# State-space lane rework: a single lane with interleaved preparation, mirrored phase tables, a hoisted input matrix, and PSUM bank sharing for the dense matmuls

A Trainium2 kernel in Tile, reviewed for correctness before it was run.

## The reference

~~~python
import math
import jax, jax.numpy as jnp
from jax import lax
import numpy as np
D_MODEL = 2048
BATCH = 1
SEQ = 512
DEPTH = 1
N_META = 16
MIX_WIDTH = D_MODEL
SSM_WIDTH = MIX_WIDTH // 2
ATTN_WIDTH = MIX_WIDTH - SSM_WIDTH
SSM_GROUP_CH = 16
SSM_GROUPS = SSM_WIDTH // SSM_GROUP_CH
SSM_STATE = 64
ATTN_HEAD_DIM = 64
ATTN_HEADS = ATTN_WIDTH // ATTN_HEAD_DIM
Q_BLOCK = 128
D_FF = (11 * D_MODEL) // 4
CONV_W = 3
IN_PROJ = SSM_WIDTH + 3 * ATTN_WIDTH
RMS_EPS = 1e-6
DT_MIN = 1e-3
DT_MAX = 1e-1
kernel_name = "hymba_s5_stickbreak_convffn"
def rmsnorm(x, g):
    xf = x.astype(jnp.float32)
    y = xf * lax.rsqrt(jnp.mean(xf * xf, axis=-1, keepdims=True) + RMS_EPS)
    return (y * g.astype(jnp.float32)).astype(x.dtype)
def _complex_scan_combine(e1, e2):
    a1r, a1i, b1r, b1i = e1
    a2r, a2i, b2r, b2i = e2
    ar = a2r * a1r - a2i * a1i
    ai = a2r * a1i + a2i * a1r
    br = a2r * b1r - a2i * b1i + b2r
    bi = a2r * b1i + a2i * b1r + b2i
    return (ar, ai, br, bi)
def s5_mixer(u, lam_re, lam_im, log_dt, b_re, b_im, c_re, c_im, d_skip, w_glu, b_glu):
    f32 = jnp.float32
    bsz, L, _ = u.shape
    uf = u.astype(f32).reshape(bsz, L, SSM_GROUPS, SSM_GROUP_CH)
    lr = jnp.minimum(lam_re.astype(f32), -1e-4)
    li = lam_im.astype(f32)
    delta = jnp.exp(log_dt.astype(f32))[:, None]
    mag = jnp.exp(lr * delta)
    ar = mag * jnp.cos(li * delta)
    ai = mag * jnp.sin(li * delta)
    den = lr * lr + li * li
    nr = ar - 1.0
    ni = ai
    fr = (nr * lr + ni * li) / den
    fi = (ni * lr - nr * li) / den
    brf = b_re.astype(f32)
    bif = b_im.astype(f32)
    bbar_r = fr[..., None] * brf - fi[..., None] * bif
    bbar_i = fr[..., None] * bif + fi[..., None] * brf
    bu_r = jnp.einsum('blgh,gph->blgp', uf, bbar_r)
    bu_i = jnp.einsum('blgh,gph->blgp', uf, bbar_i)
    a_r = jnp.broadcast_to(ar[None, None], (1, L, SSM_GROUPS, SSM_STATE))
    a_i = jnp.broadcast_to(ai[None, None], (1, L, SSM_GROUPS, SSM_STATE))
    _, _, h_r, h_i = lax.associative_scan(_complex_scan_combine, (a_r, a_i, bu_r, bu_i), axis=1)
    y = (jnp.einsum('blgp,ghp->blgh', h_r, c_re.astype(f32))
         - jnp.einsum('blgp,ghp->blgh', h_i, c_im.astype(f32))
         + d_skip.astype(f32) * uf)
    y = jax.nn.gelu(y.reshape(bsz, L, SSM_WIDTH))
    y = y * jax.nn.sigmoid(y @ w_glu.astype(f32) + b_glu.astype(f32))
    return y.astype(u.dtype)
def _stick_breaking_block(q_blk, qpos, k, v, kpos):
    scale = 1.0 / math.sqrt(ATTN_HEAD_DIM)
    z = jnp.einsum('bqhd,bkhd->bhqk', q_blk, k).astype(jnp.float32) * scale
    valid = (kpos[None, :] < qpos[:, None])[None, None]
    log_keep = jnp.where(valid, jax.nn.log_sigmoid(-z), 0.0)
    suffix = lax.cumsum(log_keep, axis=3, reverse=True) - log_keep
    w = jnp.where(valid, jnp.exp(jax.nn.log_sigmoid(z) + suffix), 0.0)
    return jnp.einsum('bhqk,bkhd->bqhd', w.astype(v.dtype), v)
def stick_breaking_attention(q, k, v):
    bsz, L, H, Dh = q.shape
    kpos = jnp.arange(L, dtype=jnp.int32)
    out_meta = _stick_breaking_block(q[:, :N_META], jnp.arange(N_META, dtype=jnp.int32), k, v, kpos)
    n_real = L - N_META
    nb = n_real // Q_BLOCK
    qb = q[:, N_META:].reshape(bsz, nb, Q_BLOCK, H, Dh).transpose(1, 0, 2, 3, 4)
    qpos = (N_META + jnp.arange(n_real, dtype=jnp.int32)).reshape(nb, Q_BLOCK)
    out = lax.map(lambda a: _stick_breaking_block(a[0], a[1], k, v, kpos), (qb, qpos))
    out = out.transpose(1, 0, 2, 3, 4).reshape(bsz, n_real, H, Dh)
    return jnp.concatenate([out_meta, out], axis=1)
def causal_depthwise_conv(x, w, b):
    c = x.shape[-1]
    y = lax.conv_general_dilated(x, w[:, None, :], window_strides=(1,), padding=[(CONV_W - 1, 0)],
                                 dimension_numbers=('NWC', 'WIO', 'NWC'), feature_group_count=c)
    return y + b
def setup_inputs(seed: int = 0) -> dict:
    key = jax.random.key(seed)
    ks = jax.random.split(key, 24)
    f32 = jnp.float32
    n = lambda k, s, sc: jax.random.normal(k, s, f32) * sc
    x = n(ks[0], (BATCH, SEQ, D_MODEL), 1.0)
    meta_tokens = n(ks[1], (N_META, D_MODEL), 1.0)
    norm_mix_g = 1.0 + n(ks[2], (DEPTH, D_MODEL), 0.02)
    w_in = n(ks[3], (DEPTH, D_MODEL, IN_PROJ), D_MODEL ** -0.5)
    ssm_lambda_re = -0.5 + n(ks[4], (DEPTH, SSM_GROUPS, SSM_STATE), 0.01)
    ssm_lambda_im = jnp.broadcast_to(jnp.pi * jnp.arange(SSM_STATE, dtype=f32),
                                     (DEPTH, SSM_GROUPS, SSM_STATE)) + 0.0
    ssm_log_dt = jax.random.uniform(ks[5], (DEPTH, SSM_GROUPS), f32,
                                    math.log(DT_MIN), math.log(DT_MAX))
    b_scale = (2.0 * SSM_GROUP_CH) ** -0.5
    ssm_b_re = n(ks[6], (DEPTH, SSM_GROUPS, SSM_STATE, SSM_GROUP_CH), b_scale)
    ssm_b_im = n(ks[7], (DEPTH, SSM_GROUPS, SSM_STATE, SSM_GROUP_CH), b_scale)
    c_scale = (2.0 * SSM_STATE) ** -0.5
    ssm_c_re = n(ks[8], (DEPTH, SSM_GROUPS, SSM_GROUP_CH, SSM_STATE), c_scale)
    ssm_c_im = n(ks[9], (DEPTH, SSM_GROUPS, SSM_GROUP_CH, SSM_STATE), c_scale)
    ssm_d = n(ks[10], (DEPTH, SSM_GROUPS, SSM_GROUP_CH), 1.0)
    w_glu = n(ks[11], (DEPTH, SSM_WIDTH, SSM_WIDTH), SSM_WIDTH ** -0.5)
    b_glu = n(ks[12], (DEPTH, SSM_WIDTH), 0.01)
    g_ssm_out = 1.0 + n(ks[13], (DEPTH, SSM_WIDTH), 0.02)
    g_attn_out = 1.0 + n(ks[14], (DEPTH, ATTN_WIDTH), 0.02)
    w_out = n(ks[15], (DEPTH, MIX_WIDTH, D_MODEL), MIX_WIDTH ** -0.5)
    norm_ffn_g = 1.0 + n(ks[16], (DEPTH, D_MODEL), 0.02)
    w_up = n(ks[17], (DEPTH, D_MODEL, 2 * D_FF), D_MODEL ** -0.5)
    conv_w = n(ks[18], (DEPTH, CONV_W, 2 * D_FF), CONV_W ** -0.5)
    conv_b = n(ks[19], (DEPTH, 2 * D_FF), 0.01)
    w_down = n(ks[20], (DEPTH, D_FF, D_MODEL), D_FF ** -0.5)
    norm_final_g = 1.0 + n(ks[21], (D_MODEL,), 0.02)
    return {"x": x, "meta_tokens": meta_tokens, "norm_mix_g": norm_mix_g, "w_in": w_in,
            "ssm_lambda_re": ssm_lambda_re, "ssm_lambda_im": ssm_lambda_im, "ssm_log_dt": ssm_log_dt,
            "ssm_b_re": ssm_b_re, "ssm_b_im": ssm_b_im, "ssm_c_re": ssm_c_re, "ssm_c_im": ssm_c_im,
            "ssm_d": ssm_d, "w_glu": w_glu, "b_glu": b_glu, "g_ssm_out": g_ssm_out,
            "g_attn_out": g_attn_out, "w_out": w_out, "norm_ffn_g": norm_ffn_g, "w_up": w_up,
            "conv_w": conv_w, "conv_b": conv_b, "w_down": w_down, "norm_final_g": norm_final_g}
def reference(x, meta_tokens, norm_mix_g, w_in, ssm_lambda_re, ssm_lambda_im, ssm_log_dt,
              ssm_b_re, ssm_b_im, ssm_c_re, ssm_c_im, ssm_d, w_glu, b_glu, g_ssm_out,
              g_attn_out, w_out, norm_ffn_g, w_up, conv_w, conv_b, w_down, norm_final_g):
    bsz = x.shape[0]
    meta = jnp.broadcast_to(meta_tokens[None].astype(x.dtype), (bsz, N_META, D_MODEL))
    h = jnp.concatenate([meta, x], axis=1)
    L = h.shape[1]
    for i in range(DEPTH):
        hn = rmsnorm(h, norm_mix_g[i])
        proj = hn @ w_in[i]
        u = proj[..., :SSM_WIDTH]
        q, k, v = jnp.split(proj[..., SSM_WIDTH:], 3, axis=-1)
        q = q.reshape(bsz, L, ATTN_HEADS, ATTN_HEAD_DIM)
        k = k.reshape(bsz, L, ATTN_HEADS, ATTN_HEAD_DIM)
        v = v.reshape(bsz, L, ATTN_HEADS, ATTN_HEAD_DIM)
        y_ssm = s5_mixer(u, ssm_lambda_re[i], ssm_lambda_im[i], ssm_log_dt[i], ssm_b_re[i],
                         ssm_b_im[i], ssm_c_re[i], ssm_c_im[i], ssm_d[i], w_glu[i], b_glu[i])
        y_attn = stick_breaking_attention(q, k, v).reshape(bsz, L, ATTN_WIDTH)
        mixed = jnp.concatenate([rmsnorm(y_ssm, g_ssm_out[i]), rmsnorm(y_attn, g_attn_out[i])], axis=-1)
        h = h + mixed @ w_out[i]
        hn = rmsnorm(h, norm_ffn_g[i])
        up = causal_depthwise_conv(hn @ w_up[i], conv_w[i], conv_b[i])
        gate, val = jnp.split(up, 2, axis=-1)
        h = h + (jax.nn.silu(gate) * val) @ w_down[i]
    out = rmsnorm(h, norm_final_g)
    return out[:, N_META:]
_first_inputs = setup_inputs
def setup_inputs(seed=0):
    import zlib
    import numpy as np
    out = dict(_first_inputs(seed))
    spreads = {}
    factors = {'norm_mix_g': 3.185,
     'ssm_lambda_re': 64.0,
     'b_glu': 22.515,
     'g_ssm_out': 15.001,
     'g_attn_out': 15.589,
     'norm_ffn_g': 5.153,
     'conv_b': 8.0,
     'norm_final_g': 7.627,
     'ssm_b_re': 2.865,
     'ssm_b_im': 2.913,
     'ssm_c_re': 2.896,
     'ssm_c_im': 2.869}
    for name, (base, spread) in spreads.items():
        noise = np.random.default_rng([zlib.crc32(name.encode()), seed]).standard_normal(out[name].shape)
        drawn = base * np.exp(spread * noise) if base else spread * noise
        out[name] = __import__('jax').numpy.asarray(drawn.astype(out[name].dtype))
    for name, factor in factors.items():
        out[name] = (out[name] * factor).astype(out[name].dtype)
    return out
_narrow_inputs = setup_inputs
def setup_inputs(seed=0):
    out = dict(_narrow_inputs(seed))
    wider = {'ssm_lambda_re': 12.0,
     'g_ssm_out': 3.55,
     'g_attn_out': 3.55,
     'conv_b': 3.72,
     'norm_final_g': 3.11}
    for name, times in wider.items():
        mean = out[name].mean()
        out[name] = (mean + times * (out[name] - mean)).astype(out[name].dtype)
    return out
_drawn_inputs = setup_inputs
def setup_inputs(seed=0):
    import zlib
    import numpy as np
    out = dict(_drawn_inputs(seed))
    spreads = {}
    factors = {'ssm_lambda_re': 200.0,
     'ssm_lambda_im': 26.816,
     'ssm_log_dt': 23.952,
     'ssm_b_re': 8.0,
     'ssm_b_im': 8.0,
     'ssm_c_re': 8.0,
     'ssm_c_im': 8.0}
    for name, (base, spread) in spreads.items():
        noise = np.random.default_rng([zlib.crc32(name.encode()), seed]).standard_normal(out[name].shape)
        drawn = base * np.exp(spread * noise) if base else spread * noise
        out[name] = __import__('jax').numpy.asarray(drawn.astype(out[name].dtype))
    for name, factor in factors.items():
        out[name] = (out[name] * factor).astype(out[name].dtype)
    return out
~~~

## The kernel before

This version passed the check below.

Parts that the change does not touch are left out, as marked.

~~~python
import math
from contextlib import ExitStack
import numpy as np
import concourse.bass as bass
import concourse.tile as tile
from concourse import mybir
from concourse._compat import with_exitstack
F32 = mybir.dt.float32
F32R = mybir.dt.float32r
BF16 = mybir.dt.bfloat16
I32 = mybir.dt.int32
U32 = mybir.dt.uint32
AF = mybir.ActivationFunctionType
ALU = mybir.AluOpType
PSUM = bass.MemoryType.PSUM
DRAM = bass.MemoryType.DRAM
P = 128
D = 2048
NM = 16
SEQ = 512
L = NM + SEQ
T0 = 14
LT = L - T0
KT = D // P
DFF = 5632
NF = DFF // P
EPS = 1e-6
NC4 = L // 4
NEG = -1.0e30
PERIOD = 1750.0
PERATT = 1350.0
HOLD = True
D0 = 7
YLAG = 2
LAGS = (2, 4, 6)
V_GMIX, V_GSSM, V_GATT, V_GFFN, V_GFIN, V_BGLU, V_CB = 0, 16, 24, 32, 48, 64, 72
V_CW = V_CB + 2 * NF
V_N = V_CW + 6 * NF
ORD = [o for p in range(8) for o in (p, p + 8)]
PROD = ("11", "s1", "s2", "s4", "s3", "12", "22")
NEEDS = {"11": ("11",), "s1": ("s1",), "s2": (), "s4": ("12",), "s3": ("s3",), "12": ("12",), "22": ("22",)}
BLOCKS = {"11": ("11",), "12": ("12",), "22": ("22",), "s1": ("21", "22"), "s3": ("21", "11")}
SUMS = {"s2": ("s1", "11"), "s4": ("s2", "12")}
READS = {x: [n for n in SUMS if x in SUMS[n]] + ["split"] for x in PROD}
ND = 6
def build(tc, io, nslots=67, manual=True):
    nc = tc.nc
    ctx = ExitStack()
    with ctx:
        if manual:
            ctx.enter_context(tc.manual_schedule())
        cst = ctx.enter_context(tc.tile_pool(name="cst", bufs=1))
        wp = ctx.enter_context(tc.tile_pool(name="wp", bufs=3))
        sl = ctx.enter_context(tc.tile_pool(name="sl", bufs=nslots))
        psd = ctx.enter_context(tc.tile_pool(name="psd", bufs=3, space=PSUM))
        psz = ctx.enter_context(tc.tile_pool(name="psz", bufs=3, space=PSUM))
        psy = ctx.enter_context(tc.tile_pool(name="psy", bufs=2, space=PSUM))
        dram = ctx.enter_context(tc.tile_pool(name="dram", bufs=1, space=DRAM))
        phase = [None, None]
        def open_phase(name):
# ... lines 61 to 63 left out
            if name:
                phase[1] = tc.tile_pool(name=name, bufs=2)
                phase[0] = phase[1].__enter__()
        def small(shape, tag, dt=F32, bufs=1):
            uid[0] += 1
            return phase[0].tile(list(shape), dt, tag=tag, bufs=bufs, name=f"{tag}_{uid[0]}")
        V, S, G, PE = nc.vector, nc.scalar, nc.gpsimd, nc.tensor
        uid = [0]
        def slot(shape, dt=F32):
            uid[0] += 1
            return sl.tile(list(shape), dt, tag="s", name=f"s{uid[0]}")
        table = [None]
        def act(out, in_, func, **kw):
            if func in (AF.Exp, AF.Ln):
                if table[0] != "explog":
                    S.preload_act_table_set("natural_log_exp_and_others")
                table[0] = "explog"
            elif func not in (AF.Abs, AF.Square, AF.Copy, AF.Identity):
                table[0] = func
            S.activation(out, in_, func, **kw)
        def tt(e, out, a, b, op):
            e.tensor_tensor(out, a, b, op=op)
        def mul(e, out, a, b):
# ... lines 87 to 89 left out
        def sub(e, out, a, b):
            e.tensor_tensor(out, a, b, op=ALU.subtract)
        vec = cst.tile([P, V_N], F32, name="vec")
        def vcol(off, j):
            return vec[:, off + j : off + j + 1]
        consts = cst.tile([P, 2, P], F32, name="consts")
        ident = consts[:, 0, :]
        ones = consts[:, 1, :]
        identb = cst.tile([P, P], BF16, name="identb")
        mask0 = cst.tile([P, P], BF16, name="mask0")
        mask = cst.tile([P, P], BF16, name="mask")
        mask5 = cst.tile([64, 16], F32, name="mask5")
        steady = cst.tile([P, L], F32, name="steady")
        epsc = cst.tile([P, 1], F32, name="epsc")
# ... lines 104 to 134 left out
        def fetch(i):
            if not i < len(plan) or i in done or i in wraw:
                return
            if isinstance(plan[i], tuple):
                f, n = plan[i]
                g = group.setdefault(f, {})
                for blk in NEEDS[n]:
                    if blk in g:
                        continue
                    if blk[0] == "1":
                        g[blk] = wp.tile([P, 8, P], F32, tag="raw", name=f"wu{f}_{blk}")
                    elif blk == "s1":
                        g[blk] = phase[0].tile([P, 8, P], F32, tag="S", bufs=3, name=f"wu{f}_{blk}")
                    else:
                        g[blk] = phase[0].tile([P, 8, P], F32, tag="raw2", bufs=2, name=f"wu{f}_{blk}")
# ... lines 150 to 158 left out
            raw = wp.tile([P, 8, P], F32, tag="raw", name=f"wr{i}")
# ... lines 160 to 162 left out
        def prep(i):
# ... lines 164 to 170 left out
            def total(a, b):
                uid[0] += 1
                t = phase[0].tile([P, 8, P], F32, tag="S", bufs=3, name=f"S{uid[0]}")
# ... lines 174 to 188 left out
        def split_hi(i):
# ... lines 190 to 194 left out
            hi = wp.tile([P, 8, P], F32R, tag="whi", name=f"wh{i}")
# ... lines 196 to 198 left out
        def split_lo(i):
# ... lines 200 to 207 left out
            else:
                raw = wraw.pop(i)
                n = plan[i].shape[1]
            hi = whi_of.pop(i)
            lo = wp.tile([P, 8, P], F32R, tag="wlo", name=f"wl{i}")
            for r in [slice(0, 3), slice(3, 8)] if i == 0 else [slice(0, n)]:
                sub(V, lo[:, r], raw[:, r], hi[:, r].bitcast(F32))
            wsp[i] = (hi, lo)
        def split_w(i):
            if i < len(plan) and i not in done and i not in wsp:
                if i in resident:
                    fetch(i)
# ... lines 220 to 222 left out
                    for x in range(2):
                        hi, lo = slot([P, 4, P], F32R), slot([P, 4, P], F32R)
                        S.copy(hi, raw[:, 4 * x : 4 * x + 4, :])
                        sub(V, lo, raw[:, 4 * x : 4 * x + 4, :], hi.bitcast(F32))
                        for y in range(4):
                            parts[0].append(hi[:, y, :])
                            parts[1].append(lo[:, y, :])
                    wsp[i] = parts
                    return
                split_lo(i)
        def next_w():
# ... lines 234 to 237 left out
            return wsp.pop(i)
        def ahead():
            split_w(pos[0] + 1)
            fetch(pos[0] + 2)
            fetch(pos[0] + 3)
        lanes = []
        credit = [0.0]
        period = [PERIOD]
        hold = [False]
        def step():
            for g in list(lanes[0]):
                if next(g, "end") == "end":
                    lanes[0].remove(g)
            if not lanes[0]:
                lanes.pop(0)
        def pulse(ns):
            if hold[0]:
                return
            credit[0] += ns
            while credit[0] >= period[0]:
                credit[0] -= period[0]
                if lanes:
                    step()
        def drain():
            while lanes:
                step()
        def mm3(ps, whi, wlo, xhi, xlo, start, stop, **kw):
            PE.matmul(ps, whi, xhi, start=start, stop=False, **kw)
            PE.matmul(ps, whi, xlo, start=False, stop=False, **kw)
            PE.matmul(ps, wlo, xhi, start=False, stop=stop, **kw)
        def bank(shape, pool=psd, tag="d"):
            uid[0] += 1
            return pool.tile(list(shape), F32, tag=tag, name=f"{tag}{uid[0]}")
        def dense(kts, halves, evac, mid=None):
            n = len(kts)
            pss = [bank([P, b - a]) for a, b in halves]
            for k in range(0, n, 8):
                w = next_w()
                for i, (a, b) in enumerate(halves):
                    for j in range(8):
                        xh, xl = kts[k + j]
                        mm3(pss[i], w[0][:, j, :], w[1][:, j, :], xh[:, a:b], xl[:, a:b], k + j == 0, k + j == n - 1)
                        if j < 7:
                            pulse(1.4 * (b - a))
                    if i == 0:
                        ahead()
                    if mid:
                        mid(k, i)
                    if k + 8 >= n:
                        evac(pss[i], a, b)
        def rms(*args, **kw):
            for _ in rms_steps(*args, **kw):
                pass
        def rms_steps(out, acc, parts, width, pool=(psy, "y"), last=()):
            n = range(len(parts))
            v, y, t = [[slot([P, 264])[:, : b - a] for a, b in parts] for _ in range(3)]
            for i, (a, b) in enumerate(parts):
                ps = bank([P, b - a], *pool)
                PE.matmul(ps, ones, acc[:, a:b], start=True, stop=not last)
                for x in last:
                    PE.matmul(ps, ones, x, start=False, stop=x is last[-1])
                act(t[i], ps, AF.Ln, bias=epsc, scale=1.0 / width)
                V.tensor_scalar(v[i], ps, 1.0 / width, EPS, op0=ALU.mult, op1=ALU.add)
                ps = None
            yield
            for i in n:
                act(y[i], t[i], AF.Exp, scale=-0.5)
            yield
            for i in n:
# ... lines 307 to 309 left out
            yield
            for i, (a, b) in enumerate(parts):
                V.scalar_tensor_tensor(out[:, a:b], t[i], 1.5, y[i], op0=ALU.add, op1=ALU.mult)
        def rstd_tile():
            uid[0] += 1
            return cst.tile([P, 528], F32, tag="rstd", bufs=2, name=f"rstd{uid[0]}")
        def acc_square(acc, first, x, n):
            if first:
                act(acc[:, :n], x, AF.Square)
            else:
                q = slot([P, 528])
                act(q[:, :n], x, AF.Square)
                add(G, acc[:, :n], acc[:, :n], q[:, :n])
        def split(x, g=None, n=528):
            hi = slot([P, n], F32R)
            lo = slot([P, n], F32R)
            if g is None:
                S.copy(hi, x)
                sub(V, lo, x, hi.bitcast(F32))
            else:
                S.mul(hi, x, g)
                V.scalar_tensor_tensor(lo, x, g, hi.bitcast(F32), op0=ALU.mult, op1=ALU.subtract)
            return hi, lo
        def ssm_params(sp):
            e = V
            prm = small([P, 3, 32], "prm")
            nc.scalar.dma_start(prm, io["prm"])
            bb = slot([P, 32, 16])
            bi = slot([P, 32, 16])
            cc = slot([P, 32, 16])
            ci = slot([P, 32, 16])
            for t, n in ((bb, "b_re"), (bi, "b_im"), (cc, "c_re"), (ci, "c_im")):
                nc.scalar.dma_start(t, io[n])
            dsk = small([P, 32], "dsk")
            nc.scalar.dma_start(dsk, io["dsk"])
            def new():
# ... lines 346 to 361 left out
            MAGIC = 12582912.0
            def rint(a, scale):
                r = ts(a, scale, ALU.mult, MAGIC, ALU.add)
                return ts(r, MAGIC, ALU.subtract)
# ... lines 366 to 379 left out
            M, A, SU = ALU.mult, ALU.add, ALU.subtract
# ... lines 381 to 413 left out
            e2 = ts(m2, 4.0, ALU.is_equal)
            ca = t2(e0, e2, SU)
            p1 = ts(m, 1.0, ALU.is_equal)
            m1 = ts(m, -1.0, ALU.is_equal)
            cb = t2(p1, m1, SU)
            yield
            ph = small([P, 2, 32], "ph")
            x1 = t2(ca, cs, M)
            x2 = t2(cb, sn, M)
            e.tensor_tensor(ph[:, 0, :], x1, x2, op=SU)
            x1 = t2(ca, sn, M)
            x2 = t2(cb, cs, M)
            e.tensor_tensor(ph[:, 1, :], x1, x2, op=A)
            AK = small([P, 2, 5, 32], "AK")
            sp["AK"] = AK
            G.memset(AK[:, 0, 0, :], 1.0)
            G.memset(AK[:, 1, 0, :], 0.0)
            e.tensor_tensor(AK[:, 0, 1, :], mag, ph[:, 0, :], op=M)
            e.tensor_tensor(AK[:, 1, 1, :], mag, ph[:, 1, :], op=M)
            yield
            ar, ai = AK[:, 0, 1, :], AK[:, 1, 1, :]
            nr = ts(ar, 1.0, SU)
            den = t2(t2(lr, lr, M), t2(li, li, M), A)
            rden = new()
            V.reciprocal(rden, den)
            yield
            ff = small([P, 2, 32], "ff")
            x1 = t2(t2(nr, lr, M), t2(ai, li, M), A)
            e.tensor_tensor(ff[:, 0, :], x1, rden, op=M)
            x1 = t2(t2(ai, lr, M), t2(nr, li, M), SU)
            e.tensor_tensor(ff[:, 1, :], x1, rden, op=M)
            m2 = t2(mag, mag, M)
            mag4 = small([P, 32], "mag4")
            e.tensor_tensor(mag4, m2, m2, op=M)
            sp["mag4"] = mag4
            def cmul_small(o, a, b):
                t1 = small([P, 2, 32], "c1", bufs=2)
                t2_ = small([P, 2, 32], "c2", bufs=2)
                mul(e, t1, a[:, 0:1, :].to_broadcast([P, 2, 32]), b)
                mul(e, t2_, a[:, 1:2, :].to_broadcast([P, 2, 32]), b)
                sub(e, o[:, 0, :], t1[:, 0, :], t2_[:, 1, :])
                add(e, o[:, 1, :], t1[:, 1, :], t2_[:, 0, :])
            yield
            cmul_small(AK[:, :, 2, :], AK[:, :, 1, :], AK[:, :, 1, :])
            cmul_small(AK[:, :, 3, :], AK[:, :, 2, :], AK[:, :, 1, :])
            yield
            cmul_small(AK[:, :, 4, :], AK[:, :, 2, :], AK[:, :, 2, :])
            def newc():
                return small([P, 2, 32], "cw", bufs=11)
            def csq(a):
                o = newc()
                cmul_small(o, a, a)
                return o
            yield
            w1 = csq(csq(ph))
            yield
            w2 = csq(w1)
            w4 = csq(w2)
            yield
            w8 = csq(w4)
            yield
            w12 = newc()
            cmul_small(w12, w8, w4)
            w24 = csq(w12)
            yield
            w48 = csq(w24)
            w96 = csq(w48)
            def table(name, n, w, pw):
                tb = small([P, n, 32], name + "r"), small([P, n, 32], name + "i")
                G.memset(tb[0][:, 0, :], 1.0)
                G.memset(tb[1][:, 0, :], 0.0)
                for c in range(2):
                    e.tensor_copy(tb[c][:, 1, :], w[:, c, :])
                k = 2
                for ws in pw:
                    yield
                    m = min(k, n - k)
                    t1 = slot([P, 8, 32])
                    t2_ = slot([P, 8, 32])
                    for c in range(2):
                        w0 = ws[:, c : c + 1, :].to_broadcast([P, m, 32])
                        w1_ = ws[:, 1 - c : 2 - c, :].to_broadcast([P, m, 32])
                        mul(e, t1[:, :m], tb[0][:, 0:m], w0)
                        mul(e, t2_[:, :m], tb[1][:, 0:m], w1_)
                        tt(e, tb[c][:, k : k + m], t1[:, :m], t2_[:, :m], SU if c == 0 else A)
                    k += m
                yield
                t1 = slot([P, n, 32])
                t2_ = slot([P, n, 32])
                mul(e, t1, tb[0], tb[0])
                mul(e, t2_, tb[1], tb[1])
                add(e, t1, t1, t2_)
                e.tensor_scalar(t1, t1, -0.5, 1.5, op0=M, op1=A)
                mul(e, tb[0], tb[0], t1)
                mul(e, tb[1], tb[1], t1)
                return tb
            AR = small([P, 2, 4, 32], "AR")
            for k in range(4):
                e.tensor_copy(AR[:, :, k, :], AK[:, :, 4 - k, :])
            sp["AR"] = AR
            yield
            sp["P0"] = yield from table("P0", 12, w1, (w2, w4, w8))
            yield
            sp["P1"] = yield from table("P1", 11, w12, (w24, w48, w96))
            sp["b"] = (bb, bi)
            sp["c"] = (cc, ci)
            sp["f"] = ff
            sp["dsk"] = dsk
            PB = [slot([P, 4, P]) for _ in range(2)]
            HB = [slot([P, 4, P]) for _ in range(4)]
            BB = [slot([P, 4, P]) for _ in range(2)]
            TB = slot([P, 4, P])
            for t in PB + HB + BB + [TB]:
                G.memset(t, 0.0)
            sp["PB"], sp["HB"], sp["BB"], sp["TB"] = PB, (HB[:2], HB[2:]), BB, TB
            yield
        udram = dram.tile([8, 4, 32, 4, NC4], F32, name="udram")
        ydram = dram.tile([8, 4, 32, 4, NC4], F32, name="ydram")
        uready, pready, mstage = [0], [0], [0]
        SP, BT = {}, {}
        def ssm_lane_a():
            open_phase("ssm")
            yield from ssm_params(SP)
            for j in range(8):
                yield from ssm_prep(j, SP)
        def ssm_lane_b():
            for j in range(8):
                while pready[0] <= j or uready[0] <= j:
                    yield
                for _ in range(0 if j else D0):
                    yield
                yield from ssm_main(j, SP)
            open_phase(None)
        def ssm_prep(j, sp):
            q0 = 4 * j
            qs = slice(q0, q0 + 4)
            P0, P1 = sp["P0"], sp["P1"]
            BT[j] = bt = {}
            E = [slot([P, 4, NC4]) for _ in range(2)]
            def outer(t, ax):
                return t[:, :, qs].rearrange("p n q -> p q n").unsqueeze(ax).to_broadcast([P, 4, 11, 12])
            def v4(t):
                return t.rearrange("p q (a b) -> p q a b", b=12)
            for c, e in ((0, V), (1, G)):
                ta, tb = slot([P, 4, NC4]), slot([P, 4, NC4])
                mul(e, v4(ta), outer(P1[0], 3), outer(P0[c], 2))
                mul(e, v4(tb), outer(P1[1], 3), outer(P0[1 - c], 2))
                tt(e, E[c], ta, tb, ALU.subtract if c == 0 else ALU.add)
            yield
            Dk = slot([P, 4, NC4])
            S.copy(Dk[:, :, 1:], sp["mag4"][:, qs].unsqueeze(2).to_broadcast([P, 4, NC4 - 1]))
            G.memset(Dk[:, :, 0:1], 0.0)
            halves = [slice(0, 64), slice(64, 128)]
            def cplx(a, b, outs, shape):
                for c in range(2):
                    t = [small([P, 256], "x", bufs=4) for i in range(2)]
                    n = int(np.prod(shape))
                    t = [x[:, :n].rearrange("p (s q h) -> p s q h", q=4, h=16) for x in t]
                    mul(G, t[0], a[0], b[c])
                    mul(G, t[1], a[1], b[1 - c])
                    for hf, r in enumerate(halves):
                        tt(G, outs[c][hf], t[0][r], t[1][r], ALU.subtract if c == 0 else ALU.add)
            bbar = [small([P, 4, 16], "bb", bufs=4) for c in range(2)]
            one = lambda t: t.unsqueeze(1)
            cplx(
                [one(sp["f"][:, c, qs].unsqueeze(2).to_broadcast([P, 4, 16])) for c in range(2)],
                [one(sp["b"][c][:, qs, :]) for c in range(2)],
                [[one(bbar[c][r]) for r in halves] for c in range(2)],
                (1, 4, 16),
            )
            yield
            full = [P, 4, 4, 16]
            def blk(t):
                return [
                    t[64 * x : 64 * x + 64].rearrange("p q (s i h) -> p s q i h", s=4, i=2)[:, :, :, x, :] for x in range(2)
                ]
            PB, HB, BB, TB = sp["PB"], sp["HB"][j % 2], sp["BB"], sp["TB"]
            while mstage[0] < j:
                yield
            rep = lambda t: t.unsqueeze(1).to_broadcast(full)
            cplx(
                [sp["AR"][:, c, :, qs].unsqueeze(3).to_broadcast(full) for c in range(2)],
                [rep(bbar[c]) for c in range(2)],
                [blk(PB[c]) for c in range(2)],
                (4, 4, 16),
            )
            yield
            cplx(
                [sp["AK"][:, c, 0:4, qs].unsqueeze(3).to_broadcast(full) for c in range(2)],
                [rep(sp["c"][c][:, qs, :]) for c in range(2)],
                [blk(HB[c]) for c in range(2)],
                (4, 4, 16),
            )
            for c in range(2):
                for x, r in enumerate(halves):
                    act(
                        blk(BB[c])[x], bbar[c][r].unsqueeze(1).to_broadcast([64, 4, 4, 16]), AF.Copy, scale=1.0 - 2.0 * c
                    )
            pready[0] = j + 1
            bt.update(E=E, Dk=Dk, HB=HB)
            yield
        def ssm_main(j, sp):
            q0 = 4 * j
            bt = BT.pop(j)
            E, Dk, HB = bt["E"], bt["Dk"], bt["HB"]
            PB, BB, TB = sp["PB"], sp["BB"], sp["TB"]
            GT = []
            for c in range(2):
                ps = bank([P, 4, P], psz, "z")
                for q in range(4):
                    PE.transpose(ps[:, q, :], PB[c][:, q, :], ident)
                g = slot([P, 4, P])
                S.copy(g, ps)
                GT.append(g)
            U = slot([P, 4, NC4])
            nc.sync.dma_start(U, udram[j].rearrange("s x q c -> (s x) q c"))
            ps = bank([P, 4, P], psz, "z")
            for q in range(4):
                for c in range(2):
                    PE.matmul(
                        ps[:, q, :], BB[c][:, q, :], HB[c][:, q, :],
                        start=q == 0 and c == 0, stop=q == 3 and c == 1, skip_group_check=True,
                    )
            for s in range(4):
                r = slice(32 * s, 32 * s + 32)
                S.copy(TB[r, :, 32 * s :], ps[r, :, 0 : P - 32 * s])
            for q in range(4):
                V.scalar_tensor_tensor(
                    TB[:, q, :], ident, sp["dsk"][:, q0 + q : q0 + q + 1], TB[:, q, :], op0=ALU.mult, op1=ALU.add
                )
            mstage[0] = j + 1
            yield
            Vc = [slot([P, 4, NC4]) for _ in range(2)]
            for c in range(2):
                for x in range(2):
                    ps = bank([P, 2, NC4], psz, "z")
                    for q in range(2):
                        PE.matmul(
                            ps[:, q, :], GT[c][:, 2 * x + q, :], U[:, 2 * x + q, :],
                            start=q == 0, stop=q == 1, skip_group_check=True,
                        )
                    act(Vc[c][:, 2 * x : 2 * x + 2, :], ps, AF.Copy, scale=1.0 - 2.0 * c)
            yield
            t = [slot([P, 4, NC4]) for _ in range(4)]
            mul(V, t[0], Vc[0], E[0])
            mul(V, t[1], Vc[1], E[1])
            yield
            mul(V, t[2], Vc[1], E[0])
            mul(V, t[3], Vc[0], E[1])
            yield
            sub(V, Vc[0], t[0], t[1])
            add(V, Vc[1], t[2], t[3])
            yield
            W = [slot([P, 4, NC4]) for _ in range(2)]
            for c in range(2):
                V.tensor_tensor_scan(
                    W[c].rearrange("p q c -> p (q c)"),
                    Dk.rearrange("p q c -> p (q c)"),
                    Vc[c].rearrange("p q c -> p (q c)"),
                    0.0,
                    op0=ALU.mult,
                    op1=ALU.add,
                )
            yield
            n1 = NC4 - 1
            t = [slot([P, 4, NC4]) for _ in range(4)]
            mul(V, t[0], W[0], E[0])
            mul(V, t[1], W[1], E[1])
            yield
            mul(V, t[2], W[1], E[0])
            mul(V, t[3], W[0], E[1])
            yield
            St = [slot([P, 4, NC4]) for _ in range(2)]
            for c in range(2):
                V.memset(St[c][:, :, 0:1], 0.0)
            add(V, St[0][:, :, 1:], t[0][:, :, :n1], t[1][:, :, :n1])
            sub(V, St[1][:, :, 1:], t[2][:, :, :n1], t[3][:, :, :n1])
            for _ in range(YLAG):
                yield
            Y = slot([P, 4, NC4])
            for x in range(2):
                ps = bank([P, 2, NC4], psz, "z")
                for q in range(2):
                    qq = 2 * x + q
                    PE.matmul(ps[:, q, :], TB[:, qq, :], U[:, qq, :], start=q == 0, stop=False, skip_group_check=True)
                    PE.matmul(ps[:, q, :], HB[0][:, qq, :], St[0][:, qq, :], start=False, stop=False, skip_group_check=True)
                    PE.matmul(ps[:, q, :], HB[1][:, qq, :], St[1][:, qq, :], start=False, stop=q == 1, skip_group_check=True)
                act(Y[:, 2 * x : 2 * x + 2, :], ps, AF.Gelu_apprx_tanh)
            nc.sync.dma_start(ydram[j].rearrange("t x q c -> (t x) q c"), Y)
            yield
        qkv = dram.tile([3, 8, P, L], F32, name="qkv")
        QT, KTS, VT = 0, 1, 2
        qkv_ready = [0]
        yatt = [None] * 8
        ydone = dram.tile([8, P, LT], F32, name="ydone")
        def at_tile(n, m):
            return small([P, 528], "at", bufs=6)[:n, :m]
        class Unit:
            def __init__(self, u):
                self.u = u
                self.ks, self.qs, self.vts = [], [], []
                self.st, self.yps = {}, {}
            def load(self, what):
                return_ = []
                for p in range(2):
                    t = slot([P, L])
                    a = 12 if what == QT else 0
                    nc.sync.dma_start(t[:, a:], qkv[what, 2 * self.u + p, :, a:])
                    return_.append(t)
                return return_
            def prep(self):
# ... lines 725 to 727 left out
                for t in kf:
                    self.ks.append(split(t))
                vf = self.load(VT)
                yield
                for p in range(2):
                    dct = {}
                    for nm, base, n in (("A", 13, 244), ("B", 257, 256), ("T", 512, 16)):
                        if nm == "T":
                            hl = [small([P, 4, 16], "qt", F32R, bufs=8) for x in range(2)]
                            for x in hl:
                                G.memset(x.bitcast(U32), 0)
# ... lines 739 to 745 left out
                        for i in range(2):
                            r = slice(64 * i, 64 * i + 64)
                            S.copy(hl[0][r, h0 + i, :], qf[p][r, base : base + n])
                            sub(V, hl[1][r, h0 + i, :], qf[p][r, base : base + n], hl[0][r, h0 + i, :].bitcast(F32))
                        dct[nm] = (hl[0], hl[1], base)
                    self.qs.append(dct)
                    yield
                for v in vf:
                    vt = slot([P, 4, P])
                    vt4 = small([16, P], "vt4", bufs=4)
                    ps = bank([P, 4, P], psz, "z")
                    for t in range(4):
                        PE.transpose(ps[:, t, :], v[:, P * t : P * t + P], ident)
                    S.copy(vt, ps)
                    ps = bank([16, P], psz, "z")
                    PE.transpose(ps, v[:, 512:528], ident)
                    S.copy(vt4, ps)
                    self.vts.append((vt, vt4))
                for p in range(2):
                    yatt[2 * self.u + p] = slot([P, LT])
# ... lines 766 to 863 left out
            def stage_c(self, it):
                y = yatt[2 * self.u : 2 * self.u + 2]
                if it is None:
# ... lines 867 to 877 left out
                    for p in range(2):
# ... lines 879 to 883 left out
                        if self.u < 3:
                            nc.sync.dma_start(ydone[j], y[p])
                            yatt[j] = None
                    return
# ... lines 888 to 892 left out
                for x in self.items[:-1]:
                    if x in self.st and x[0] == j and x[1][-1] <= hs[-1]:
                        w = self.st.pop(x)
                        for g, hd in enumerate((0, 2, 1, 3) if j == 0 else x[1]):
                            ws[hd] = w[:, (j + 1) * g : (j + 1) * (g + 1), :]
                if hs[0] < 2:
                    self.yps[j] = bank([P, 2, n], psy, "y")
                yp = self.yps[j]
                for p in sorted({hd // 2 for hd in ws}):
                    for t in range(j + 1):
                        for i in range(2):
                            PE.matmul(
                                yp[64 * i : 64 * i + 64, p, :], self.vts[p][0][:, t, 64 * i : 64 * i + 64], ws[2 * p + i][:, t, :],
                                start=t == 0 and p == 0, stop=t == j, skip_group_check=True,
                            )
                if hs[-1] == 3:
# ... lines 909 to 913 left out
        def att_lane():
# ... lines 915 to 922 left out
            for u in range(4):
                while qkv_ready[0] <= u:
                    yield
                un = Unit(u)
# ... lines 927 to 930 left out
                for it in un.items:
                    un.stage_a(it)
                    for lag, f in ((A2, un.stage_a2), (B, un.stage_b), (C, un.stage_c)):
                        todo.setdefault(now + lag, []).append((f, it))
                    for _ in range(2):
                        due()
                        now += 1
                        yield
            while todo:
                due()
                now += 1
                yield
            for j in range(6):
                yatt[j] = slot([P, LT])
                nc.sync.dma_start(yatt[j], ydone[j])
            yield
            for j in (6, 7, 0, 1, 2, 3, 4, 5):
                ya[j] = split(yatt[j], vcol(V_GATT, j), LT)
                if j % 2:
                    yield
            open_phase("ffn")
        lanes.append([ssm_lane_a(), ssm_lane_b()])
        lanes.append([att_lane()])
        HF = [(0, 264), (264, 528)]
        HQ = [(12, 270), (270, 528)]
        accx = slot([P, 528])
        xg, xraw = [], []
        def load_x(k):
            x = slot([P, L])
            nc.sync.dma_start(x, io["xT"][k])
            xraw.append(x)
        def split_x(k):
            xg.append(split(xraw[k], vcol(V_GMIX, k), L))
            if k:
                square_x(k)
        def square_x(k):
            if k == 0:
                act(accx[:, :L], xraw[k], AF.Square)
            else:
                q = slot([P, 528])
                act(q[:, :L], xraw[k], AF.Square)
                add(G, accx[:, :L], accx[:, :L], q[:, :L])
        G.memset(epsc, EPS)
        act(cst.tile([P, 1], F32, name="warm"), epsc, AF.Square)
        load_x(0)
        nc.sync.dma_start(vec, io["vec"])
        fetch(0)
        load_x(1)
# ... lines 979 to 982 left out
        split_x(1)
        nc.sync.dma_start(consts, io["consts"])
        fetch(1)
        banks = [bank([P, 264], *pl) for pl in [(psd, "d")] * 3 + [(psz, "z")] * 3]
        us = [slot([P, 4, NC4]) for _ in range(3)]
        w = None
        rstd = rstd_tile()
        for k in range(KT):
# ... lines 991 to 993 left out
            for j in range(3):
                i = 3 * k + j
                if i % 8 == 0:
                    w = next_w()
                for x, (a, b) in enumerate(HF):
                    xh, xl = xg[k]
                    mm3(banks[2 * j + x], w[0][:, i % 8, :], w[1][:, i % 8, :], xh[:, a:b], xl[:, a:b], k == 0, k == KT - 1)
                if i % 8 == 4:
                    ahead()
                if j < 2 and len(xg) < min(KT, 2 * k + 4):
                    split_x(len(xg))
            if k == 2:
                make_consts()
# ... lines 1007 to 1011 left out
        def evac_u(j, u, ps, a, b):
            uv = u.rearrange("p s c -> p c s")[:, a // 4 : b // 4, :]
            mul(V, uv, ps.rearrange("p (c s) -> p c s", s=4), rstd[:, a:b].rearrange("p (c s) -> p c s", s=4))
            if b == L:
                nc.sync.dma_start(udram[j].rearrange("s x q c -> (x q) s c"), u)
                uready[0] = j + 1
        for j in range(3):
            for x, (a, b) in enumerate(HF):
                evac_u(j, us[j], banks[2 * j + x], a, b)
        us = banks = None
# ... lines 1022 to 1059 left out
        HG = [(12, 272), (272, 528)]
# ... lines 1061 to 1095 left out
        HT = [(0, 258), (258, 514)]
# ... lines 1097 to 1126 left out
        HX = 258
        hres = dram.tile([KT, P, LT], F32, name="hres")
        X = {n: [None] * 8 for n in PROD}
# ... lines 1130 to 1156 left out
        EARLY = 5
# ... lines 1158 to 1168 left out
        ncw = cst.tile([P, 3 * NF], F32, name="ncw")
        S.mul(ncw, vec[:, V_CW + 3 * NF : V_CW + 6 * NF], -1.0)
        rstd_f = rstd_tile()
        fact = dram.tile([NF, P, SEQ], F32, name="fact")
# ... lines 1173 to 1188 left out
        def later(n):
            while n and queue:
# ... lines 1191 to 1193 left out
                else:
                    x()
                    n -= 1
        def copy(ps, n):
            t = slot([P, HX])[:, :n]
            S.copy(t, ps)
# ... lines 1200 to 1362 left out
def layout(x, meta_tokens, norm_mix_g, w_in, ssm_lambda_re, ssm_lambda_im, ssm_log_dt, ssm_b_re, ssm_b_im,
# ... lines 1364 to 1412 left out
    a["mask5"] = np.tile(np.where(kk[None] < kk[:, None], 0.0, NEG), (4, 1)).astype(f)
    a["consts"] = ac(np.stack([np.eye(P, dtype=f), np.ones((P, P), f)], 1))
    return {k: v.astype(f, copy=False) for k, v in a.items()}
def kernel(**inputs):
# ... lines 1417 to 1420 left out
    io = {k: nc.dram_tensor(k, v.shape, F32, kind="ExternalInput").ap() for k, v in arrays.items()}
    io["out"] = nc.dram_tensor("out", (D, SEQ), F32, kind="ExternalOutput").ap()
# ... lines 1423 to 1427 left out
~~~

## The change

The change shortens the state-space branch that runs in the gaps of the dense matmuls. The phase table of 132 entries is centred on entry 60, so 72 entries are multiplied out and the other 60 are conjugate copies. The discretised B matrix is computed once for all groups, and preparation of block j+1 is issued in pieces inside block j. While this branch runs, dense matmuls also rotate through the two PSUM banks that attention does not yet need.

~~~diff
--- before.py
+++ after.py
@@ -26,13 +26,12 @@
 NF = DFF // P
 EPS = 1e-6
 NC4 = L // 4
 NEG = -1.0e30
-PERIOD = 1750.0
+PERIOD = 1600.0
 PERATT = 1350.0
 HOLD = True
-D0 = 7
-YLAG = 2
+MIR = 60
 LAGS = (2, 4, 6)
 V_GMIX, V_GSSM, V_GATT, V_GFFN, V_GFIN, V_BGLU, V_CB = 0, 16, 24, 32, 48, 64, 72
 V_CW = V_CB + 2 * NF
 V_N = V_CW + 6 * NF
@@ -267,11 +266,15 @@
             PE.matmul(ps, wlo, xhi, start=False, stop=stop, **kw)
         def bank(shape, pool=psd, tag="d"):
             uid[0] += 1
             return pool.tile(list(shape), F32, tag=tag, name=f"{tag}{uid[0]}")
+        turn = [0]
+        def dbank(shape):
+            turn[0] += 1
+            return bank(shape, psy, "y") if len(lanes) == 2 and turn[0] % 5 > 2 else bank(shape)
         def dense(kts, halves, evac, mid=None):
             n = len(kts)
-            pss = [bank([P, b - a]) for a, b in halves]
+            pss = [dbank([P, b - a]) for a, b in halves]
             for k in range(0, n, 8):
                 w = next_w()
                 for i, (a, b) in enumerate(halves):
                     for j in range(8):
@@ -476,9 +479,8 @@
             cmul_small(w12, w8, w4)
             w24 = csq(w12)
             yield
             w48 = csq(w24)
-            w96 = csq(w48)
             def table(name, n, w, pw):
                 tb = small([P, n, 32], name + "r"), small([P, n, 32], name + "i")
                 G.memset(tb[0][:, 0, :], 1.0)
                 G.memset(tb[1][:, 0, :], 0.0)
@@ -506,19 +508,27 @@
                 e.tensor_scalar(t1, t1, -0.5, 1.5, op0=M, op1=A)
                 mul(e, tb[0], tb[0], t1)
                 mul(e, tb[1], tb[1], t1)
                 return tb
+            yield
+            bbar = [slot([P, 32, 16]) for c in range(2)]
+            for c in range(2):
+                fc = [ff[:, x, :].unsqueeze(2).to_broadcast([P, 32, 16]) for x in (0, 1)]
+                t1, t2_ = slot([P, 32, 16]), slot([P, 32, 16])
+                mul(e, t1, fc[0], (bb, bi)[c])
+                mul(e, t2_, fc[1], (bb, bi)[1 - c])
+                tt(e, bbar[c], t1, t2_, SU if c == 0 else A)
+                yield
+            sp["bbar"] = bbar
             AR = small([P, 2, 4, 32], "AR")
             for k in range(4):
-                e.tensor_copy(AR[:, :, k, :], AK[:, :, 4 - k, :])
+                S.copy(AR[:, :, k, :], AK[:, :, 4 - k, :])
             sp["AR"] = AR
             yield
             sp["P0"] = yield from table("P0", 12, w1, (w2, w4, w8))
             yield
-            sp["P1"] = yield from table("P1", 11, w12, (w24, w48, w96))
-            sp["b"] = (bb, bi)
+            sp["P1"] = yield from table("P1", 6, w12, (w24, w48))
             sp["c"] = (cc, ci)
-            sp["f"] = ff
             sp["dsk"] = dsk
             PB = [slot([P, 4, P]) for _ in range(2)]
             HB = [slot([P, 4, P]) for _ in range(4)]
             BB = [slot([P, 4, P]) for _ in range(2)]
@@ -528,132 +538,114 @@
             sp["PB"], sp["HB"], sp["BB"], sp["TB"] = PB, (HB[:2], HB[2:]), BB, TB
             yield
         udram = dram.tile([8, 4, 32, 4, NC4], F32, name="udram")
         ydram = dram.tile([8, 4, 32, 4, NC4], F32, name="ydram")
-        uready, pready, mstage = [0], [0], [0]
+        uready = [0]
         SP, BT = {}, {}
-        def ssm_lane_a():
+        def ssm_lane():
             open_phase("ssm")
             yield from ssm_params(SP)
+            yield from ssm_prep(0, SP)
             for j in range(8):
-                yield from ssm_prep(j, SP)
-        def ssm_lane_b():
-            for j in range(8):
-                while pready[0] <= j or uready[0] <= j:
+                while uready[0] <= j:
                     yield
-                for _ in range(0 if j else D0):
-                    yield
-                yield from ssm_main(j, SP)
+                yield from ssm_main(j, SP, ssm_prep(j + 1, SP) if j < 7 else iter(()))
             open_phase(None)
+        halves = [slice(0, 64), slice(64, 128)]
         def ssm_prep(j, sp):
             q0 = 4 * j
             qs = slice(q0, q0 + 4)
             P0, P1 = sp["P0"], sp["P1"]
             BT[j] = bt = {}
             E = [slot([P, 4, NC4]) for _ in range(2)]
             def outer(t, ax):
-                return t[:, :, qs].rearrange("p n q -> p q n").unsqueeze(ax).to_broadcast([P, 4, 11, 12])
+                return t[:, :, qs].rearrange("p n q -> p q n").unsqueeze(ax).to_broadcast([P, 4, 6, 12])
             def v4(t):
                 return t.rearrange("p q (a b) -> p q a b", b=12)
-            for c, e in ((0, V), (1, G)):
-                ta, tb = slot([P, 4, NC4]), slot([P, 4, NC4])
-                mul(e, v4(ta), outer(P1[0], 3), outer(P0[c], 2))
-                mul(e, v4(tb), outer(P1[1], 3), outer(P0[1 - c], 2))
-                tt(e, E[c], ta, tb, ALU.subtract if c == 0 else ALU.add)
-            yield
+            for c in range(2):
+                ta, tb = slot([P, 4, 72]), slot([P, 4, 72])
+                mul(V, v4(ta), outer(P1[0], 3), outer(P0[c], 2))
+                mul(V, v4(tb), outer(P1[1], 3), outer(P0[1 - c], 2))
+                tt(V, E[c][:, :, MIR:], ta, tb, ALU.subtract if c == 0 else ALU.add)
+                act(E[c][:, :, MIR - 1 :: -1], E[c][:, :, MIR + 1 : 2 * MIR + 1], AF.Copy, scale=1.0 - 2.0 * c)
+                if c == 0:
+                    yield
             Dk = slot([P, 4, NC4])
             S.copy(Dk[:, :, 1:], sp["mag4"][:, qs].unsqueeze(2).to_broadcast([P, 4, NC4 - 1]))
             G.memset(Dk[:, :, 0:1], 0.0)
-            halves = [slice(0, 64), slice(64, 128)]
-            def cplx(a, b, outs, shape):
-                for c in range(2):
-                    t = [small([P, 256], "x", bufs=4) for i in range(2)]
-                    n = int(np.prod(shape))
-                    t = [x[:, :n].rearrange("p (s q h) -> p s q h", q=4, h=16) for x in t]
-                    mul(G, t[0], a[0], b[c])
-                    mul(G, t[1], a[1], b[1 - c])
-                    for hf, r in enumerate(halves):
-                        tt(G, outs[c][hf], t[0][r], t[1][r], ALU.subtract if c == 0 else ALU.add)
-            bbar = [small([P, 4, 16], "bb", bufs=4) for c in range(2)]
-            one = lambda t: t.unsqueeze(1)
-            cplx(
-                [one(sp["f"][:, c, qs].unsqueeze(2).to_broadcast([P, 4, 16])) for c in range(2)],
-                [one(sp["b"][c][:, qs, :]) for c in range(2)],
-                [[one(bbar[c][r]) for r in halves] for c in range(2)],
-                (1, 4, 16),
-            )
             yield
             full = [P, 4, 4, 16]
             def blk(t):
                 return [
                     t[64 * x : 64 * x + 64].rearrange("p q (s i h) -> p s q i h", s=4, i=2)[:, :, :, x, :] for x in range(2)
                 ]
-            PB, HB, BB, TB = sp["PB"], sp["HB"][j % 2], sp["BB"], sp["TB"]
-            while mstage[0] < j:
+            def cplx(c, a, b, out):
+                t = [small([P, 256], "x", bufs=4).rearrange("p (s q h) -> p s q h", q=4, h=16) for i in range(2)]
+                mul(V, t[0], a[0], b[c])
+                mul(V, t[1], a[1], b[1 - c])
+                tt(V, t[0], t[0], t[1], ALU.subtract if c == 0 else ALU.add)
+                for hf, r in enumerate(halves):
+                    S.copy(blk(out)[hf], t[0][r])
+            PB, HB, BB = sp["PB"], sp["HB"][j % 2], sp["BB"]
+            rep = lambda t: t[:, qs, :].unsqueeze(1).to_broadcast(full)
+            kk = [sp["AK"][:, c, 0:4, qs].unsqueeze(3).to_broadcast(full) for c in range(2)]
+            rr = [sp["AR"][:, c, :, qs].unsqueeze(3).to_broadcast(full) for c in range(2)]
+            cplx(0, kk, [rep(t) for t in sp["c"]], HB[0])
+            yield
+            for c in range(2):
+                cplx(c, rr, [rep(t) for t in sp["bbar"]], PB[c])
+                for x, r in enumerate(halves):
+                    b = sp["bbar"][c][r, qs, :]
+                    act(blk(BB[c])[x], b.unsqueeze(1).to_broadcast([64, 4, 4, 16]), AF.Copy, scale=1.0 - 2.0 * c)
                 yield
-            rep = lambda t: t.unsqueeze(1).to_broadcast(full)
-            cplx(
-                [sp["AR"][:, c, :, qs].unsqueeze(3).to_broadcast(full) for c in range(2)],
-                [rep(bbar[c]) for c in range(2)],
-                [blk(PB[c]) for c in range(2)],
-                (4, 4, 16),
-            )
-            yield
-            cplx(
-                [sp["AK"][:, c, 0:4, qs].unsqueeze(3).to_broadcast(full) for c in range(2)],
-                [rep(sp["c"][c][:, qs, :]) for c in range(2)],
-                [blk(HB[c]) for c in range(2)],
-                (4, 4, 16),
-            )
-            for c in range(2):
-                for x, r in enumerate(halves):
-                    act(
-                        blk(BB[c])[x], bbar[c][r].unsqueeze(1).to_broadcast([64, 4, 4, 16]), AF.Copy, scale=1.0 - 2.0 * c
-                    )
-            pready[0] = j + 1
+            cplx(1, kk, [rep(t) for t in sp["c"]], HB[1])
             bt.update(E=E, Dk=Dk, HB=HB)
             yield
-        def ssm_main(j, sp):
+        def ssm_main(j, sp, ahead):
             q0 = 4 * j
             bt = BT.pop(j)
             E, Dk, HB = bt["E"], bt["Dk"], bt["HB"]
             PB, BB, TB = sp["PB"], sp["BB"], sp["TB"]
+            U = slot([P, 4, NC4])
+            nc.sync.dma_start(U, udram[j].rearrange("s x q c -> (s x) q c"))
             GT = []
             for c in range(2):
                 ps = bank([P, 4, P], psz, "z")
                 for q in range(4):
                     PE.transpose(ps[:, q, :], PB[c][:, q, :], ident)
                 g = slot([P, 4, P])
                 S.copy(g, ps)
                 GT.append(g)
-            U = slot([P, 4, NC4])
-            nc.sync.dma_start(U, udram[j].rearrange("s x q c -> (s x) q c"))
             ps = bank([P, 4, P], psz, "z")
             for q in range(4):
                 for c in range(2):
                     PE.matmul(
                         ps[:, q, :], BB[c][:, q, :], HB[c][:, q, :],
                         start=q == 0 and c == 0, stop=q == 3 and c == 1, skip_group_check=True,
                     )
-            for s in range(4):
-                r = slice(32 * s, 32 * s + 32)
-                S.copy(TB[r, :, 32 * s :], ps[r, :, 0 : P - 32 * s])
+            next(ahead, None)
+            yield
+            Vc = [slot([P, 4, NC4]) for _ in range(2)]
+            for c in range(2):
+                for x in range(2):
+                    pv = bank([P, 2, NC4], psz, "z")
+                    for q in range(2):
+                        PE.matmul(
+                            pv[:, q, :], GT[c][:, 2 * x + q, :], U[:, 2 * x + q, :],
+                            start=q == 0, stop=q == 1, skip_group_check=True,
+                        )
+                    act(Vc[c][:, 2 * x : 2 * x + 2, :], pv, AF.Copy, scale=1.0 - 2.0 * c)
+                if c == 0:
+                    for s in range(4):
+                        r = slice(32 * s, 32 * s + 32)
+                        S.copy(TB[r, :, 32 * s :], ps[r, :, 0 : P - 32 * s])
+            next(ahead, None)
+            yield
             for q in range(4):
                 V.scalar_tensor_tensor(
                     TB[:, q, :], ident, sp["dsk"][:, q0 + q : q0 + q + 1], TB[:, q, :], op0=ALU.mult, op1=ALU.add
                 )
-            mstage[0] = j + 1
-            yield
-            Vc = [slot([P, 4, NC4]) for _ in range(2)]
-            for c in range(2):
-                for x in range(2):
-                    ps = bank([P, 2, NC4], psz, "z")
-                    for q in range(2):
-                        PE.matmul(
-                            ps[:, q, :], GT[c][:, 2 * x + q, :], U[:, 2 * x + q, :],
-                            start=q == 0, stop=q == 1, skip_group_check=True,
-                        )
-                    act(Vc[c][:, 2 * x : 2 * x + 2, :], ps, AF.Copy, scale=1.0 - 2.0 * c)
+            next(ahead, None)
             yield
             t = [slot([P, 4, NC4]) for _ in range(4)]
             mul(V, t[0], Vc[0], E[0])
             mul(V, t[1], Vc[1], E[1])
@@ -684,13 +676,16 @@
             mul(V, t[3], W[0], E[1])
             yield
             St = [slot([P, 4, NC4]) for _ in range(2)]
             for c in range(2):
-                V.memset(St[c][:, :, 0:1], 0.0)
+                G.memset(St[c][:, :, 0:1], 0.0)
             add(V, St[0][:, :, 1:], t[0][:, :, :n1], t[1][:, :, :n1])
             sub(V, St[1][:, :, 1:], t[2][:, :, :n1], t[3][:, :, :n1])
-            for _ in range(YLAG):
-                yield
+            yield
+            next(ahead, None)
+            yield
+            next(ahead, None)
+            yield
             Y = slot([P, 4, NC4])
             for x in range(2):
                 ps = bank([P, 2, NC4], psz, "z")
                 for q in range(2):
@@ -699,8 +694,10 @@
                     PE.matmul(ps[:, q, :], HB[0][:, qq, :], St[0][:, qq, :], start=False, stop=False, skip_group_check=True)
                     PE.matmul(ps[:, q, :], HB[1][:, qq, :], St[1][:, qq, :], start=False, stop=q == 1, skip_group_check=True)
                 act(Y[:, 2 * x : 2 * x + 2, :], ps, AF.Gelu_apprx_tanh)
             nc.sync.dma_start(ydram[j].rearrange("t x q c -> (t x) q c"), Y)
+            for _ in ahead:
+                pass
             yield
         qkv = dram.tile([3, 8, P, L], F32, name="qkv")
         QT, KTS, VT = 0, 1, 2
         qkv_ready = [0]
@@ -948,9 +945,9 @@
                 ya[j] = split(yatt[j], vcol(V_GATT, j), LT)
                 if j % 2:
                     yield
             open_phase("ffn")
-        lanes.append([ssm_lane_a(), ssm_lane_b()])
+        lanes.append([ssm_lane()])
         lanes.append([att_lane()])
         HF = [(0, 264), (264, 528)]
         HQ = [(12, 270), (270, 528)]
         accx = slot([P, 528])
~~~

## The check

The check is the build for the chip, then a run in the instruction-level simulator with its race detector on. The run must end, and the outputs must be finite and agree with the reference within bounds. The ways it can end:

A. it passes
B. a data race: two accesses to the same memory (SBUF, PSUM or DRAM) that nothing orders, a PSUM bank conflict among them
C. a semaphore race: a wait that different increments can meet, or an increment or clear that is not ordered with a wait and can change what the wait sees
D. deadlock or hang: instructions wait on each other for ever, whether the build finds the cycle, the simulator stops, or the run times out
E. NaN or inf turns up in an output or on the way
F. wrong values: finite, but they differ from the reference by more than the check allows
G. a read of memory that was never written or still holds another tile's data, or an access out of bounds
H. the build refuses the kernel: no space, an operand or instruction that the hardware rules do not allow, or a check of the builder such as low-precision accumulation
I. the chip stops the program with an error

## The review, before the run

**Phase table (least trusted).**
- `table("P1", 6, w12, (w24, w48))` gives powers 0, 12, …, 60, and with P0's 12 entries it covers 0..71. That is the width of `E[c][:, :, MIR:]` (132 − 60).
- The mirror `E[c][:, :, MIR - 1 :: -1]` covers indices 59..0, which is 60 elements. Its source 61..120 is also 60 elements, so entry 60−m receives power m.
- The scale `1.0 - 2.0 * c` conjugates the copy. Every entry is then w^(n−60).
- The extra w^−60 cancels, because `Vc` is multiplied by E and `W` by conj(E) at the same indices, with a real decay between.
- Source and destination do not overlap, and entry 60 stays unmirrored.
- What cannot be closed from the text is whether slicing accepts a negative step, and whether dependency tracking sees the right range for it. No shown line of the earlier version uses one.

**B matrix.** `fr*br - fi*bi` and `fr*bi + fi*br` match the reference. Shapes are [P,32] broadcast to [P,32,16], then sliced by `qs`. `bb` and `bi` have no later reader.

**Interleaving.**
- `ssm_prep` has six segments: E[0]; E[1] and Dk; HB[0]; PB[0]/BB[0]; PB[1]/BB[1]; HB[1].
- `ssm_main` makes five `next(ahead, None)` calls, and `for _ in ahead` finishes the sixth. `bt.update` therefore runs before `BT.pop(j+1)`.
- Segments 4 and 5 overwrite PB and BB after block j's transposes and BB×HB matmuls have been issued.
- HB alternates by `j % 2`, and its previous reader is block j−1.
- TB is rewritten after block j−1's Y matmuls. Its `S.copy` precedes the `ident`/`dsk` update, and its lower blocks stay zero.
- Tile supplies semaphores for these orders, and no manual counts exist. Block 7 receives `iter(())`.

**PSUM z, three banks.** TB's `ps` stays live across one yield. In the Vc loop the old `pv` and the new `pv` join it, which makes exactly three even under Python-reference lifetime. At Y, the old `ps`, the last `pv` and the new bank again make three. Each wait is on an earlier ScalarE or VectorE read, so no cycle forms.

**PSUM y, two banks.**
- `dbank` sends turns 3 and 4 of every five to `psy`, and only while `len(lanes) == 2`. `step()` runs only `lanes[0]`, so attention is not competing then.
- The dangerous case is the state-space lane ending inside a dense call that holds both y banks. Attention's `stage_c` would wait for a release that sits behind later matmuls in PE order.
- One dense call of 16 k-tiles pulses about 28 × 1.4 × 264 ≈ 10.3 µs. That is at most eight steps at 1350 ns.
- The visible attention prep has at least three yields, and the third of `LAGS` is 6. Assuming that value is `stage_c`'s lag, the first `stage_c` comes at about step ten or later. Later dense calls take `psd` only, so the margin holds but is not large.

**Slots (67).** The old scheme could hold E and Dk for j, j+1 and j+2. The new one holds j and j+1 only, so the steady peak drops by about three. The parameter stage adds `bbar` and two temporaries but stays below the main peak. The `ssm` phase pool shrinks.

**Lane length.** A block now takes 13 yields against 11, with PERIOD at 1600 instead of 1750 and D0 gone. Total time is about equal, so the lane should end near the same point of the dense work.

**Other checks.**
- `G.memset` on St column 0 and the V writes from column 1 are disjoint. Dk already uses two engines in this way.
- `cplx` works in place elementwise. Its halves are copied by ScalarE from partition 0 to 0 and from 64 to 64.
- ScalarE replaces some GpSimd writes, all SBUF to SBUF, in fp32 with no narrowing.
- Conjugate mirroring is safe numerically, since the table stage pulls magnitudes to one.
- `w96`, `sp["f"]`, `sp["b"]`, `pready` and `mstage` have no visible remaining user.

Chances: A 74%, B 5%, C 1%, D 7%, E 1%, F 3%, G 2%, H 6%, I 1%.

Forecast: A

## The result

The version passed the check. It also gave the right result on a Trainium2 chip.

## Why

The version passed and gave the right result on a chip. The points below show why the risky places hold. None of the slips named was run.

**Phase table.** `table("P1", 6, w12, (w24, w48))` grows from two entries to four with `w24`, then to six with `w48`. With P0's twelve it gives powers 0 to 71, exactly the 72 columns of `E[c][:, :, MIR:]`.
- The mirror reads columns 61 to 120 and writes 59 down to 0, 60 columns each, so nothing overlaps. A source starting at `MIR` instead of `MIR + 1` would shift every mirrored power by one.
- A conjugate equals an inverse only at modulus one. `table` applies `-0.5, 1.5` to the squared modulus and scales both parts, which pulls the modulus to one.
- The sign is `1.0 - 2.0 * c`: the real part is copied and the imaginary part negated.
- The constant phase of 60 steps drops out. `Vc` is multiplied by `E`, the scan uses only the real `Dk`, and `W` is multiplied by the conjugate of `E` at the same column.

**Preparation inside the previous block.** `ssm_prep` yields six times. `ssm_main` has five `next(ahead, None)` calls, and `for _ in ahead` runs the last segment, which holds `bt.update`. Without that loop, the next block would find no `E` in its dictionary.
- PB and BB are rewritten by the fourth and fifth calls, after `add(V, St[0]...`. In code order that is well behind the transposes and the BB×HB matmuls of the current block. Calling all of `ahead` first would have put the next block's PB in front of the current transposes.
- HB uses `sp["HB"][j % 2]`, so the set being written was last read by the previous block.
- TB is one buffer. Its copies follow the previous block's Y matmuls in code order, and Tile's tracking turns that order into waits. The deleted `mstage` gate did not guard TB: it held back the writes of PB, BB and HB in `ssm_prep`, and the placing of the calls on `ahead` now does that.

**PSUM z, three banks.** TB's `ps` stays in use across a yield while the `pv` banks rotate through the other two. If a bank stays held for as long as its Python name does, which `ps = None` in `rms_steps` suggests, the peak is three: `ps`, the old `pv` and the new one. The same count holds at Y. Under that reading a fourth live name would have run out of banks. Within the lane, each reuse of a z bank waits on ScalarE reads that stand earlier in code order.

**PSUM y, two banks.** `dbank` takes y only when `len(lanes) == 2`, and `step()` then advances only `lanes[0]`, so attention is not yet running.
- The risk lies in the call during which the state-space lane ends. In code order, the dense call has taken its y banks, an attention step would then emit `stage_c` matmuls, and the dense call's remaining matmuls and final `evac` come after.
- There `stage_c` would be the waiter, and the dense call would hold the bank with its release behind the waiter in the PE stream.
- With 16 k-tiles, a dense call makes 28 pulses of at most 369.6 ns, about 10.3 µs, or at most eight steps at 1350 ns.
- Attention prep shows at least three yields. If `stage_c` carries the lag 6, it first runs at about the tenth step.
- A lag near 2, or a dense call of twice the depth that straddles the change of lane, could have closed the cycle.

**Input matrix and St.** `bbar` follows the reference formula, and `bb` and `bi` have no visible later use. The GpSimd memset covers column 0 of St, and the vector writes start at column 1.

**Not settled.** The passing run does not show how close the y margin came, nor how many of the 67 slots were live at the peak. The assignment of the lags to the stages is not visible. No run isolates any single part of the change.

## On a chip

A simulator pass leaves open whether silicon keeps the written-bits of PSUM as modelled for groups that share a bank, such as the `start=q == 0` matmuls with `skip_group_check=True`, and whether its Gelu table agrees closely enough. The Trainium skill, "PSUM — Partial Sum Buffer", says a mistake with those bits gives wrong numbers and no error. For this version the right result on the chip answers both for the inputs used there.

## The review in hindsight

The forecast of a pass was right. The deciding steps were counts. Under "Phase table", the 72 computed and 60 mirrored columns were matched, and the step "The extra w^−60 cancels" was tied to the real decay. Under "Interleaving", five calls plus the final loop were set against six segments, which puts `bt.update` before `BT.pop(j+1)`.

The review called the phase table the least trusted place and left open whether slicing accepts a negative step, which no earlier visible line used. The run answered that: the build and the chip both took the slice.

The y-bank passage found a deadlock worth fearing and bounded it with eight steps against about ten. It marked as an assumption that the third lag belongs to `stage_c`, which was fair.

One step is thin: "the lane should end near the same point of the dense work". It rests on a count of yields and on the periods, and leaves out the waits on `uready`. The y-bank argument did not need it, since the eight-step bound holds wherever the lane ends inside a dense call of at most 16 k-tiles.

## What to carry to other kernels

When a table is replaced by a mirrored half, check the column counts on both sides, the unit modulus that lets a conjugate stand for an inverse, and that the constant offset cancels through everything between the two uses. When a generator's work is fed into another in pieces, count yields against calls and place each overwrite behind the last read in code order, and see what turns that order into a wait. When a pool is lent to another phase, look at the call that straddles the handover: its release must not stand behind the new owner's first wait in the same engine's stream.
